# A change to a kernel

A Trainium2 kernel in Tile for eight cores. Each change is traced through the code before it is run; then its result is given, and at the end why.

## The inputs

From the reference program:

~~~python
D_MODEL = 1024
BATCH = 1
SEQ = 256
DEPTH = 2
CHUNK = 64
HEAD_DIM = 64
MIX_WIDTH = D_MODEL
A_WIDTH = 3 * MIX_WIDTH // 8
B_WIDTH = 3 * MIX_WIDTH // 8
LRU_WIDTH = MIX_WIDTH - A_WIDTH - B_WIDTH
A_HEADS = A_WIDTH // HEAD_DIM
A_KV_HEADS = 2
A_GROUP = A_HEADS // A_KV_HEADS
B_HEADS = B_WIDTH // HEAD_DIM
WINDOW = 128
WINDOW_CHUNKS = WINDOW // CHUNK
B_LEFT_CHUNKS = 8
B_BAND = (B_LEFT_CHUNKS + 1) * CHUNK
REL_CLIP = 256
LRU_BLOCKS = 4
LRU_BLOCK_W = LRU_WIDTH // LRU_BLOCKS
CONV_WIDTH = 4
LRU_C = 8.0
ROT_DIM = HEAD_DIM // 4
ROPE_THETA = 500000.0
N_MEM = 256
CROSS_HEADS = 4
CROSS_HEAD_DIM = D_MODEL // CROSS_HEADS
D_FF = ((8 * D_MODEL // 3 + 127) // 128) * 128
EPS = 1e-6
NEG_INF = -1e30
MIX_SIZES = [A_WIDTH, A_KV_HEADS * HEAD_DIM, A_KV_HEADS * HEAD_DIM,
             B_WIDTH, B_WIDTH, B_WIDTH,
             LRU_WIDTH, LRU_WIDTH]
MIX_IN = sum(MIX_SIZES)
MIX_SPLITS = [int(v) for v in np.cumsum(MIX_SIZES)[:-1]]
~~~

The reference program's inputs, by name, type and shape, before any split over the cores:

~~~text
x: bfloat16 [1, 256, 1024]
mem: bfloat16 [1, 256, 1024]
ffn1_norm: bfloat16 [2, 1024]
ffn1_w_in: bfloat16 [2, 1024, 5632]
ffn1_w_out: bfloat16 [2, 2816, 1024]
mix_norm: bfloat16 [2, 1024]
w_in: bfloat16 [2, 1024, 2304]
attn_sinks: bfloat16 [2, 6]
rel_bias: bfloat16 [2, 6, 513]
conv_w: bfloat16 [2, 4, 256]
conv_b: bfloat16 [2, 256]
rg_a_w: bfloat16 [2, 4, 64, 64]
rg_a_b: bfloat16 [2, 256]
rg_x_w: bfloat16 [2, 4, 64, 64]
rg_x_b: bfloat16 [2, 256]
lru_lambda: bfloat16 [2, 256]
group_norm: bfloat16 [2, 1024]
w_out: bfloat16 [2, 1024, 1024]
cross_norm: bfloat16 [2, 1024]
mem_norm: bfloat16 [2, 1024]
w_cq: bfloat16 [2, 1024, 1024]
w_ckv: bfloat16 [2, 1024, 2048]
w_co: bfloat16 [2, 1024, 1024]
ffn2_norm: bfloat16 [2, 1024]
ffn2_w_in: bfloat16 [2, 1024, 5632]
ffn2_w_out: bfloat16 [2, 2816, 1024]
final_norm: bfloat16 [1024]
~~~

## The kernel

This version passes the check below.

~~~python
import numpy as np
import ml_dtypes
from concourse import mybir
import concourse.bass as bass
from concourse.dve_ops import TENSOR_MUL_SAT
A = mybir.AluOpType
F = mybir.ActivationFunctionType
X = mybir.AxisListType.X
BF = mybir.dt.bfloat16
F32 = mybir.dt.float32
FR = mybir.dt.float32r
G8 = [list(range(8))]
EPS = 1e-6
NEG = -1e30
OFF = 4.0
DLY = 5.0
BGC = 1.5
LIM = 43.0
CORES = ("core_a", "core_b", "hbm")
PAIRS = ("core_a", "core_b")
def input_shard_spec():
    return {
        "ffn1_w_out": (None, CORES, None),
        "ffn2_w_out": (None, CORES, None),
        "w_out": (None, None, CORES),
        "w_cq": (None, None, PAIRS),
        "w_co": (None, PAIRS, None),
        "conv_w": (None, None, PAIRS),
        "conv_b": (None, PAIRS),
        "rg_a_w": (None, PAIRS, None, None),
        "rg_x_w": (None, PAIRS, None, None),
        "rg_a_b": (None, PAIRS),
        "rg_x_b": (None, PAIRS),
        "lru_lambda": (None, PAIRS),
    }
def _consts():
    bf = ml_dtypes.bfloat16
    ident = np.eye(128, dtype=np.float32)
    anti = ident[::-1].copy()
    ones = np.ones((128, 128), np.float32)
    blk = np.zeros((128, 128), np.float32)
    blk[:64, :64] = 1
    blk[64:, 64:] = 1
    rot = np.zeros((128, 128), np.float32)
    for d in range(8):
        rot[d + 8, d] = -1.0
        rot[d, d + 8] = 1.0
    half = 0.5 * ident
    ind = np.zeros((128, 128), np.float32)
    ind[0, :64] = 1
    ind[1, 64:] = 1
    cb = np.stack([ident, anti, ones, blk, rot, half, ind], axis=1).astype(bf)
    pos = np.arange(256, dtype=np.float64)
    inv = 500000.0 ** (-np.arange(0, 16, 2, dtype=np.float64) / 16)
    ang = pos[None, :] * inv[:, None]
    cs = np.concatenate([np.cos(ang), np.cos(ang)], 0)
    sn = np.concatenate([np.sin(ang), np.sin(ang)], 0)
    tab = np.stack([cs, sn], axis=1).astype(np.float32)
    m0 = np.zeros((2, 128), np.float32)
    m0[0, 64:] = NEG
    m1 = np.zeros((2, 256), np.float32)
    m1[0, 0:64] = NEG
    m1[0, 192:256] = NEG
    m1[1, 0:128] = NEG
    m = np.zeros((2, 2, 386), np.float32)
    m[:, :, 0:128] = m0[:, None, :]
    m[:, :, 129:385] = m1[:, None, :]
    return cb, tab, m.astype(bf)
def kernel(tc, ins, outs):
    nc = tc.nc
    V, S, PE, SY, GP = nc.vector, nc.scalar, nc.tensor, nc.sync, nc.gpsimd
    act = S.activation
    cb_np, tab_np, m0_np = _consts()
    cb_d = nc.inline_tensor(cb_np, name="c_mats")
    tab_d = nc.inline_tensor(tab_np, name="c_rope")
    m0_d = nc.inline_tensor(m0_np, name="c_m0")
    S.preload_act_table_set("natural_log_exp_and_others")
    pid = nc.sync.partition_id()
    pidt = nc.tensor.partition_id()
    headg = nc.gpsimd.partition_id() % 6
    tq = pidt % 2
    head = pid % 6
    kvg = head // 3
    blk = pid // 2
    from contextlib import ExitStack
    with ExitStack() as es:
        wp = es.enter_context(tc.sbuf_pool(name="wp", bufs=1))
        sp = es.enter_context(tc.sbuf_pool(name="sp", bufs=2))
        pp = es.enter_context(tc.psum_pool(name="pp", bufs=1))
        def W(shape, dt, name, tag=None, bufs=1):
            return wp.tile(shape, dt, name=name, tag=tag or name, bufs=bufs)
        def ps(shape, dt=F32):
            return pp.tile(shape, dt, name="ps", tag="ps", bufs=6)
        def psb(shape, dt=F32):
            return pp.tile(shape, dt, name="pb", tag="pb", bufs=2)
        def sb(shape, dt, tag, bufs=None):
            if bufs:
                return sp.tile(shape, dt, name=tag, tag=tag, bufs=bufs)
            return sp.tile(shape, dt, name=tag, tag=tag, bufs=2 if tag[:-1] in ("xT", "xs", "xb", "fx") else 1)
        cb = W([128, 7, 128], BF, "cb")
        SY.dma_start(out=cb[:], in_=cb_d[:, :, :])
        ident, anti, ones, blkones, rot, halfI, ind = (cb[:, i, :] for i in range(7))
        cr = W([128, 4, 128], FR, "cr")
        identF = W([128, 128], F32, "identF")
        identR, halfR, rotR, onesR = (cr[:, i, :] for i in range(4))
        xtm = W([128, 2, 1024], BF, "xtm", "tm")
        SY.dma_start(out=xtm[:], in_=ins["x"][0].rearrange("(t p) d -> p t d", p=128))
        xsm = W([128, 2, 128], BF, "xsm")
        SY.dma_start(out=xsm[:], in_=ins["x"][0][:, bass.ds(pid * 128, 128)].rearrange("(t p) d -> p t d", p=128))
        grow1 = W([16, 128], BF, "grow1")
        SY.dma_start(out=grow1[:], in_=ins["ffn1_norm"].rearrange("l (k p) -> (l k) p", p=128))
        epsb = W([128, 1], F32, "epsb")
        V.memset(epsb[:], EPS)
        V.tensor_copy(identR, ident)
        V.tensor_copy(identF[:], ident)
        V.tensor_copy(halfR, halfI)
        V.tensor_copy(rotR, rot)
        V.tensor_copy(onesR, ones)
        ln16 = W([128, 1], F32, "ln16")
        V.memset(ln16[:], float(np.log(1.0 / 16.0)))
        Wf, Wo, Wm, Wy, Wyc, Wq, Wkv, Wco = {}, {}, {}, {}, {}, {}, {}, {}
        def load_ffn(l, f):
            w = W([128, 8, 704], BF, f"wf{l}{f}", "wf", 2)
            src = ins[f"ffn{f}_w_in"][l]
            for c in range(2):
                kk = slice(c * 4, c * 4 + 4)
                for u in range(2):
                    SY.dma_start(
                        out=w[:, kk, u * 352:(u + 1) * 352],
                        in_=src[c * 512:(c + 1) * 512, bass.ds(pid * 352 + u * 2816, 352)].rearrange("(k p) f -> p k f", p=128))
                    if u and c == 0:
                        yield
            yield
            Wf[l, f] = w
            o = W([128, 3, 1024], BF, f"wo{l}{f}", "wo", 2)
            osrc = ins[f"ffn{f}_w_out"][l]
            SY.dma_start(out=o[:, 0:2, :], in_=osrc[0:256, :].rearrange("(k p) f -> p k f", p=128))
            SY.dma_start(out=o[0:96, 2, :], in_=osrc[256:352, :])
            Wo[l, f] = o
            yield
        def load_mix(l):
            w = W([128, 8, 512], BF, f"wm{l}", "wm", 1)
            src = ins["w_in"][l].rearrange("(k p) f -> p k f", p=128)
            offs = [head * 64, head * 64 + 640, kvg * 64 + 384, head * 64 + 1024, kvg * 64 + 512, head * 64 + 1408,
                    blk * 64 + 1792, blk * 64 + 2048]
            for i, o in enumerate(offs):
                SY.dma_start(out=w[:, :, i * 64:(i + 1) * 64], in_=src[:, :, bass.ds(o, 64)])
                if i % 2:
                    yield
            Wm[l] = w
            y = W([128, 6, 128], BF, f"wy{l}")
            wsrc = ins["w_out"][l]
            SY.dma_start(out=y[0:64, :, :], in_=wsrc[0:384, :].rearrange("(s d) f -> d s f", d=64))
            SY.dma_start(out=y[64:128, :, :], in_=wsrc[384:768, :].rearrange("(s d) f -> d s f", d=64))
            yc = W([64, 4, 128], BF, f"wyc{l}")
            SY.dma_start(out=yc[:], in_=wsrc[768:1024, :].rearrange("(s d) f -> d s f", d=64))
            Wy[l], Wyc[l] = y, yc
            yield
        def load_cross(l):
            q = W([128, 8, 256], BF, f"wq{l}", "wq", 1)
            SY.dma_start(out=q[:], in_=ins["w_cq"][l].rearrange("(k p) f -> p k f", p=128))
            yield
            kv = W([128, 8, 512], BF, f"wkv{l}", "wkv", 1)
            src = ins["w_ckv"][l].rearrange("(k p) f -> p k f", p=128)
            for u in range(2):
                SY.dma_start(out=kv[:, :, u * 256:(u + 1) * 256], in_=src[:, :, bass.ds(blk * 256 + u * 1024, 256)])
                yield
            co = W([128, 2, 1024], BF, f"wco{l}", "wco", 1)
            SY.dma_start(out=co[:], in_=ins["w_co"][l].rearrange("(k p) f -> p k f", p=128))
            Wq[l], Wkv[l], Wco[l] = q, kv, co
            yield
        grow = W([100, 128], BF, "grow")
        V.memset(grow[:], 0.0)
        for i, nm in ((1, "mix_norm"), (3, "mem_norm"), (2, "cross_norm"), (4, "ffn2_norm")):
            GP.dma_start(out=grow[i * 16:(i + 1) * 16, :], in_=ins[nm].rearrange("l (k p) -> (l k) p", p=128))
        lrow = W([16, 64], BF, "lrow")
        for l in range(2):
            GP.dma_start(out=lrow[l * 4:l * 4 + 4, :], in_=ins["conv_w"][l])
        for j, nm in enumerate(["conv_b", "rg_a_b", "rg_x_b", "lru_lambda"]):
            GP.dma_start(out=lrow[8 + 2 * j:10 + 2 * j, :], in_=ins[nm][:, :])
        wax2 = W([64, 2, 2, 64], BF, "wax2")
        GP.dma_start(out=wax2[:, :, 0, :], in_=ins["rg_a_w"][:, 0, :, :].rearrange("l c d -> c l d"))
        GP.dma_start(out=wax2[:, :, 1, :], in_=ins["rg_x_w"][:, 0, :, :].rearrange("l c d -> c l d"))
        wax = [wax2[:, l] for l in range(2)]
        tab = W([16, 2, 256], F32, "tab")
        GP.dma_start(out=tab[:], in_=tab_d[:, :, :])
        amt = W([2, 2, 386], BF, "amt")
        GP.dma_start(out=amt[:], in_=m0_d[:, :, :])
        sk = ins["attn_sinks"][:, :]
        for c in (128, 385):
            GP.dma_start(out=amt[:, :, c:c + 1], in_=bass.AP(sk.tensor, headg * 1, [[0, 2], [6, 2], [1, 1]]))
        am = [(amt[:, l, 0:129], amt[:, l, 129:386]) for l in range(2)]
        TB = []
        rb = ins["rel_bias"][:, :, :]
        for l in range(2):
            tb = W([128, 2, 128], BF, f"tb{l}")
            GP.dma_start(out=tb[:], in_=bass.AP(rb.tensor, headg * 513 + (l * 6 * 513 + 129), [[1, 128], [128, 2], [1, 128]]))
            TB.append(tb)
        gnr = ins["group_norm"]
        for o in range(2):
            for l in range(2):
                GP.dma_start(out=grow[80 + l * 10:86 + l * 10, o * 64:(o + 1) * 64], in_=gnr[l][o * 384:(o + 1) * 384].rearrange("(s d) -> s d", d=64))
        for l in range(2):
            GP.dma_start(out=grow[86 + l * 10:90 + l * 10, 0:64], in_=gnr[l][768:1024].rearrange("(s d) -> s d", d=64))
        late = {}
        def load_mem():
            late["m"] = mtm = W([128, 2, 1024], BF, "mtm", "tm")
            SY.dma_start(out=mtm[:], in_=ins["mem"][0].rearrange("(t p) d -> p t d", p=128))
            yield
        def load_fin():
            late["g"] = gfin = W([128, 1024], BF, "gfin", "wq", 1)
            SY.dma_start(out=gfin[:], in_=ins["final_norm"][:].partition_broadcast(128))
            yield
        LQ = [("f01", load_ffn(0, 1)), ("m0", load_mix(0)), ("mem", load_mem()), ("c0", load_cross(0)), ("f02", load_ffn(0, 2)),
              ("f11", load_ffn(1, 1)), ("m1", load_mix(1)), ("c1", load_cross(1)), ("f12", load_ffn(1, 2)), ("fin", load_fin())]
        loaded = {}
        now = [0.0]
        def ld(n=1, until=None):
            while LQ and (n > 0 if until is None else until not in loaded):
                try:
                    next(LQ[0][1])
                    n -= 1
                except StopIteration:
                    loaded[LQ.pop(0)[0]] = now[0]
        scr = W([1, 1], BF, "scr")
        scrf = W([1, 1], F32, "scrf")
        def token(tile):
            if not LQ:
                return
            a = tile[(slice(0, 1),) * 2] if len(tile.shape) == 2 else tile[0:1, 0, 0:1]
            if tile.dtype == BF:
                SY.dma_start(out=scr[:], in_=a)
            else:
                SY.dma_start(out=scrf[:], in_=a.bitcast(F32) if tile.dtype == FR else a)
            ld(1)
        ld(until="f01")
        ld(until="m0")
        gcol1 = W([128, 16], F32, "gcol1")
        p = psb([128, 16], BF)
        PE.transpose(p[:], grow1[:], ident[0:16, 0:16])
        V.tensor_copy(gcol1[:], p[:])
        gcol = W([128, 100], F32, "gcol")
        def gcol_setup():
            p = psb([128, 100], BF)
            PE.transpose(p[:], grow[:], ident[0:100, 0:100])
            V.tensor_copy(gcol[:], p[:])
            yield
        xT0 = []
        for t in range(2):
            xt = sb([128, 8, 128], BF, f"xT{t}")
            for hf in range(2):
                p = ps([128, 4, 128], BF)
                for k in range(4):
                    PE.transpose(p[:, k, :], xtm[:, t, (hf * 4 + k) * 128:(hf * 4 + k + 1) * 128], ident)
                (V.tensor_copy if hf else S.copy)(xt[:, hf * 4:hf * 4 + 4, :], p[:])
            xT0.append(xt)
        xs = []
        for t in range(2):
            p = ps([128, 128], BF)
            PE.transpose(p[:], xsm[:, t, :], ident)
            x0 = sb([128, 128], F32, f"xs{t}")
            V.tensor_copy(x0[:], p[:])
            xs.append(x0)
        def scale_rows(w, n, gc, col, width):
            for k in range(n):
                if k % 3 == 2:
                    act(w[:, k, 0:width], w[:, k, 0:width], F.Copy, scale=gc[:, col + k:col + k + 1])
                else:
                    V.tensor_scalar(w[:, k, 0:width], w[:, k, 0:width], gc[:, col + k:col + k + 1], None, A.mult)
                if k % 2:
                    yield
        def gather(t, src, tag, pat="R p f -> S p R f", parts=128, width=128, dt=BF, tok_src=None):
            dst = sb([parts, 8, width], dt, f"{tag}{t}")
            with tc.collective(replica_groups=G8, shared_outs=[dst[:]], sems=1, stream=f"h{t}") as cc:
                inc = cc.remote_dma_broadcast_einops(dst[:], src[:], remote_sem=cc.sems[0], repeat=pat)
                cc.wait_inc(cc.sems[0], inc, acquire=[dst[:]])
            if tag != "gc":
                token(tok_src or src)
            return dst
        def a2a(t, src, tag, width, dt=BF):
            dst = sb([128, 8, width], dt, f"{tag}{t}")
            with tc.collective(replica_groups=G8, shared_outs=[dst[:]], sems=1, stream=f"h{t}") as cc:
                inc = cc.remote_dma_broadcast_einops(dst[:], src[:], remote_sem=cc.sems[0], rearrange="R p S f -> S p R f")
                cc.wait_inc(cc.sems[0], inc, acquire=[dst[:]])
            token(src)
            return dst
        def squares(t, xT, n=8, parts=128, tag="sq"):
            sq = sb([parts, n, 128], BF, f"{tag}{t}")
            h = n // 2
            if xT.dtype == FR:
                xT = xT[:].bitcast(F32)
            act(sq[:, 0:h, :], xT[:, 0:h, :], F.Square)
            V.tensor_tensor(sq[:, h:n, :], xT[:, h:n, :], xT[:, h:n, :], A.mult)
            return sq
        def rstd(dst, src, d, parts, tag, bias=None):
            ln = dst if dst.dtype == F32 else sb([128, 128], F32, tag)[0:parts, 0:src.shape[-1]]
            act(ln, src, F.Ln, scale=1.0 / d, bias=epsb[0:parts, :])
            if bias is None:
                act(dst, ln, F.Exp, scale=-0.5)
            else:
                act(dst, ln, F.Exp, scale=-0.5, bias=bias)
        def rows(t, sq):
            p = ps([128, 128])
            for k in range(8):
                PE.matmul(p[:], ones, sq[:, k, :], start=k == 0, stop=k == 7)
            r = sb([128, 128], F32, f"rb{t}")
            rstd(r[:], p[:], 1024.0, 128, f"lnr{t}")
            return r
        def update(t, pacc, hl=False, g=True):
            xb = sb([128, 2, 128] if hl else [128, 128], BF, f"xh{t}" if hl else f"xb{t}")
            hi = xb[:, 0, :] if hl else xb[:]
            V.tensor_tensor(hi, pacc, xs[t][:], A.add)
            xn = sb([128, 128], F32, f"xs{t}")
            V.tensor_tensor(xn[:], pacc, xs[t][:], A.add)
            xs[t] = xn
            if not hl:
                return gather(t, xb, "xT") if g else None
            V.tensor_tensor(xb[:, 1, :], xn[:], hi, A.subtract)
            return gather(t, xb[:].rearrange("p a f -> p (a f)"), "fx", width=256, tok_src=xb)
        def sigmoid(dst, e):
            act(e, e, F.Ln, bias=1.0)
            act(dst, e, F.Exp, scale=-1.0)
        TW = [128, 128, 96]
        def split(hi, lo, src, scale=None):
            if scale is None:
                V.tensor_copy(hi, src)
                V.tensor_tensor(lo, src, hi, A.subtract)
            else:
                act(hi, src, F.Copy, scale=scale)
                V.scalar_tensor_tensor(lo, src, scale, hi, A.mult, A.subtract)
        def ffn(l, f, t, xT):
            w, o = Wf[l, f], Wo[l, f]
            hp = l == 0 and f == 1
            if hp:
                xin = [sb([128, 8, 128], BF, f"xT{t}"), sb([128, 8, 128], BF, f"fx{t}")]
                for k in range(8):
                    split(xin[0][:, k, :], xin[1][:, k, :], xT[:, k, :], gcol1[:, k:k + 1])
            elif l == 0:
                xin = [xT[:, :, 0:128], xT[:, :, 128:256]]
            else:
                xin = [xT]
            nx = len(xin)
            xq = xT if hp else xin[0]
            if hp:
                sq = sb([128, 8, 128], FR, f"gc{t}")
                for k in range(2):
                    act(sq[:, k * 4:k * 4 + 4, :], xq[:, k * 4:k * 4 + 4, :], F.Square)
            else:
                sq = squares(t, xq)
            pgu = []
            aT = []
            def chain(m):
                n = TW[m]
                h = sb([128, 128], F32, f"h{t}", 2)
                V.custom_op(TENSOR_MUL_SAT, out=h[0:n], in0=pgu[m][0:n, 0, :], in1=r[0:n], s0=1e30, s1=-LIM)
                e = sb([128, 128], F32, f"e{t}", 2)
                act(e[0:n], h[0:n], F.Exp, scale=-1.0)
                sigmoid(e[0:n], e[0:n])
                V.tensor_tensor(h[0:n], h[0:n], r[0:n], A.mult)
                V.tensor_tensor(h[0:n], pgu[m][0:n, 1, :], h[0:n], A.mult)
                a = sb([128, 2, 128], BF, f"aT{t}", 3)
                if hp:
                    V.tensor_tensor(h[0:n], h[0:n], e[0:n], A.mult)
                    split(a[0:n, 0, :], a[0:n, 1, :], h[0:n])
                else:
                    V.tensor_tensor(a[0:n, 0, :], h[0:n], e[0:n], A.mult)
                aT.append(a)
            for m in range(3):
                n = TW[m]
                pt = ps([128, 3, 128])
                pgu.append(pt)
                for u in range(2):
                    for k in range(8 * nx):
                        PE.matmul(pt[0:n, u, :], w[:, k // nx, u * 352 + m * 128:u * 352 + m * 128 + n], xin[k % nx][:, k // nx, :], start=k == 0, stop=k == 8 * nx - 1)
                if m == 0:
                    for k in range(8):
                        PE.matmul(pt[:, 2, :], onesR if hp else ones, sq[:, k, :], start=k == 0, stop=k == 7)
                    r = sb([128, 128], F32, f"rb{t}")
                    rstd(r[:], pt[:, 2, :], 1024.0, 128, f"lnr{t}")
                yield 0.9 * nx + (0.5 if m == 0 else 0)
                if m:
                    chain(m - 1)
            chain(2)
            na = 2 if hp else 1
            yield 1.5
            part = sb([128, 8, 128], FR if hp else BF, f"fx{t}")
            pos = [ps([128, 4, 128]) for _ in range(2)]
            for k in range(3):
                n = TW[k]
                for jj in range(8):
                    for b in range(na):
                        PE.matmul(pos[jj // 4][:, jj % 4, :], o[0:n, k, jj * 128:(jj + 1) * 128], aT[k][0:n, b, :],
                                  start=k == 0 and b == 0 and jj % 4 == 0, stop=k == 2 and b == na - 1, skip_group_check=True)
            S.copy(part[:, 0:4, :], pos[0][:])
            V.tensor_copy(part[:, 4:8, :], pos[1][:])
            rx = a2a(t, part, "fx", 128, FR if hp else BF)
            yield 4.5
            p = ps([128, 128])
            for r8 in range(8):
                PE.matmul(p[:], halfR if hp else halfI, rx[:, r8, :], start=r8 == 0, stop=r8 == 7)
            nxt = update(t, p[:], hl=hp)
            yield 3.5
            return nxt
        kT, vt, xrb, hlast = {}, {}, {}, {}
        lcol = W([64, 16], F32, "lcol")
        negc, negc2, dconv = [], [], []
        MT = [FR, BF]
        zero3 = W([64, 3], F32, "zero3")
        V.memset(zero3[:], 0.0)
        waxR = W([64, 2, 64], FR, "waxR")
        def lru_setup():
            V.tensor_copy(waxR[:], wax[0])
            wax[0] = waxR
            p = psb([64, 16], BF)
            PE.transpose(p[:], lrow[:], ident[0:16, 0:16])
            V.tensor_copy(lcol[:], p[:])
            for l in range(2):
                y = W([64, 1], F32, f"spy{l}")
                V.tensor_scalar(y[:], lcol[:, 14 + l:15 + l], -1.0, None, A.mult)
                c = W([64, 1], F32, f"spc{l}")
                V.tensor_scalar(c[:], y[:], LIM, None, A.min)
                act(c[:], c[:], F.Exp)
                act(c[:], c[:], F.Ln, bias=1.0)
                n1 = W([64, 1], F32, f"negc{l}")
                V.tensor_tensor(n1[:], c[:], y[:], A.max)
                V.tensor_scalar(n1[:], n1[:], -8.0, None, A.mult)
                n2 = W([64, 1], F32, f"negcc{l}")
                V.tensor_scalar(n2[:], n1[:], 2.0, None, A.mult)
                negc.append(n1)
                negc2.append(n2)
                d = W([64, 4, 64], MT[l], f"dconv{l}")
                for j in range(4):
                    V.tensor_scalar(d[:, j, :], ident[0:64, 0:64], lcol[:, l * 4 + j:l * 4 + j + 1], None, A.mult)
                dconv.append(d)
                kT[l] = W([128, 256], MT[l], f"kT{l}")
                xrb[l] = W([64, 259], MT[l], f"xrb{l}")
                V.tensor_copy(xrb[l][:, 0:3], zero3[:])
                V.memset(TB[l][0:64, 0, 0:64], NEG)
                yield
        def softmax(t, p, L, Lk, tag, dt=BF):
            nm = sb([128, 1], F32, f"nm{tag}{t}")
            V.tensor_reduce(nm[:], p[:, 0:L], X, A.max, negate=True)
            pr = sb([128, 257], F32 if dt == FR else BF, f"pr{tag}{t}")
            sm = sb([128, 1], F32, f"sm{tag}{t}")
            act(pr[:, 0:L], p[:, 0:L], F.Exp, bias=nm[:], accum_out=sm[:])
            yield
            V.reciprocal(sm[:], sm[:])
            V.tensor_scalar(pr[:, 0:Lk], pr[:, 0:Lk], sm[:], None, A.mult)
            pt = ps([128, 2, 128], F32 if dt == FR else BF)
            n = Lk // 128
            for i in range(n):
                PE.transpose(pt[:, i, :], pr[:, i * 128:(i + 1) * 128], identF[:] if dt == FR else ident)
            yield
            pT = sb([128, 2, 128], dt, f"pT{tag}{t}")
            V.tensor_copy(pT[:, 0:n, :], pt[:, 0:n, :])
            return pT
        def par(*gens):
            live = list(gens)
            while live:
                for g in list(live):
                    try:
                        next(g)
                    except StopIteration:
                        live.remove(g)
                yield 1.0
        def mix(l, t, xT):
            dt = MT[l]
            hp = l == 0
            rf = (lambda a: a.bitcast(F32)) if hp else (lambda a: a)
            w = Wm[l]
            if hp:
                xh, xl = xT[:, :, 0:128], xT[:, :, 128:256]
                terms = [(w[0], xh), (w[0], xl), (w[1], xh)]
            else:
                xh = xT
                terms = [(w, xT)]
            n3 = 8 * len(terms)
            st = lambda i: dict(start=i == 0, stop=i == n3 - 1)
            sq = squares(t, xh)
            pqk = ps([128, 3, 128])
            for i in range(2):
                for k in range(n3):
                    ww, xx = terms[k // 8]
                    PE.matmul(pqk[:, i, :], ww[:, k % 8, i * 128:(i + 1) * 128], xx[:, k % 8, :], **st(k))
                if i == 0:
                    for k in range(8):
                        PE.matmul(pqk[:, 2, :], ones, sq[:, k, :], start=k == 0, stop=k == 7)
                    r = sb([128, 128], F32, f"rb{t}")
                    rstd(r[:], pqk[:, 2, :], 1024.0, 128, f"lnr{t}")
                yield 0.45 * len(terms)
            pl = ps([64, 2, 128])
            for i in range(2):
                for k in range(n3):
                    ww, xx = terms[k // 8]
                    PE.matmul(pl[:, i, :], ww[:, k % 8, 384 + i * 64:448 + i * 64], xx[:, k % 8, :], **st(k))
                yield 0.45 * len(terms)
            pv = ps([128, 132])
            for k in range(8):
                PE.matmul(pv[:, 128:129], sq[:, k, :], ones[:, 0:1], start=k == 0, stop=k == 7)
            for k in range(n3):
                ww, xx = terms[k // 8]
                PE.matmul(pv[:, 0:128], xx[:, k % 8, :], ww[:, k % 8, 256:384], **st(k))
            tok = slice(t * 128, (t + 1) * 128)
            q = sb([128, 128], dt, f"q{t}")
            V.scalar_tensor_tensor(q[:], pqk[:, 0, :], 0.125, r[:], A.mult, A.mult)
            V.tensor_tensor(kT[l][:, tok], pqk[:, 1, :], r[:], A.mult)
            xr = xrb[l]
            V.tensor_tensor(xr[:, 3 + t * 128:131 + t * 128], pl[:, 0, :], r[0:64], A.mult)
            g = sb([64, 128], F32, f"gt{t}")
            V.tensor_tensor(g[:], pl[:, 1, :], r[0:64], A.mult)
            rc = sb([128, 1], F32, f"rc{t}")
            rstd(rc[:], pv[:, 128:129], 1024.0, 128, f"lnc{t}")
            v = sb([128, 128], dt, f"vt{l}{t}", 1)
            act(v[:], pv[:, 0:128], F.Copy, scale=rc[:])
            vt[l, t] = v
            yield 0.45 * len(terms)
            Lk = 128 * (t + 1)
            res = {}
            def headB():
                pb = ps([128, 256])
                for kt in range(t + 1):
                    PE.matmul(pb[:, kt * 128:(kt + 1) * 128], TB[l][:, t - kt, :], anti, start=True, stop=False, skip_group_check=True)
                    PE.matmul(pb[:, kt * 128:(kt + 1) * 128], q[64:128, :], kT[l][64:128, kt * 128:(kt + 1) * 128], start=False, stop=True, skip_group_check=True)
                res["b"] = yield from softmax(t, pb, Lk, Lk, "b", dt)
                yield
            def headA():
                prt = ps([16, 2, 128])
                ro = (rotR if hp else rot)[0:16, 0:16]
                PE.matmul(prt[:, 0, :], ro, q[0:16, :], start=True, stop=True)
                PE.matmul(prt[:, 1, :], ro, kT[l][0:16, tok], start=True, stop=True)
                rt = sb([16, 2, 128], F32, f"rt{t}")
                for i in range(2):
                    V.tensor_tensor(rt[:, i, :], prt[:, i, :], tab[:, 1, tok], A.mult)
                for i, dst in enumerate((q[0:16, :], kT[l][0:16, tok])):
                    V.tensor_tensor(dst, rf(dst), tab[:, 0, tok], A.mult)
                    V.tensor_tensor(dst, rf(dst), rt[:, i, :], A.add)
                pa = ps([128, 257])
                PE.matmul(pa[:, 0:Lk + 1], ind[0:2, :], am[l][t], start=True, stop=False, skip_group_check=True)
                PE.matmul(pa[:, 0:Lk], q[0:64, :], kT[l][0:64, 0:Lk], start=False, stop=True, skip_group_check=True)
                res["a"] = yield from softmax(t, pa, Lk + 1, Lk, "a", dt)
                yield
            def lru():
                pcv = ps([64, 128])
                for j in range(4):
                    PE.matmul(pcv[:], dconv[l][:, j, :], xr[:, t * 128 + j:t * 128 + j + 128], start=j == 0, stop=j == 3)
                xc = sb([64, 128], dt, f"xc{t}")
                act(xc[:], pcv[:], F.Identity, bias=lcol[:, 8 + l:9 + l])
                pri = ps([64, 2, 128])
                for i in range(2):
                    PE.matmul(pri[:, i, :], wax[l][:, i, :], xc[:], start=True, stop=True)
                z = sb([64, 3, 128], F32, f"z{t}")
                g2 = sb([64, 128], F32, f"g2{t}")
                V.tensor_tensor(g2[:], g[:], g[:], A.mult)
                V.tensor_scalar(g2[:], g2[:], 0.044715 * 1.5957691216057308, 1.5957691216057308, A.mult, A.add)
                V.custom_op(TENSOR_MUL_SAT, out=z[:, 2, :], in0=g2[:], in1=g[:], s0=1e30, s1=-LIM)
                for i in range(2):
                    V.tensor_scalar(z[:, i, :], pri[:, i, :], lcol[:, 10 + 2 * i + l:11 + 2 * i + l], -LIM, A.add, A.max)
                act(z[:], z[:], F.Exp, scale=-1.0)
                yield
                act(z[:], z[:], F.Ln, bias=1.0)
                act(z[:], z[:], F.Exp, scale=-1.0)
                yield
                av = sb([64, 128], F32, f"av{t}")
                act(av[:], z[:, 0, :], F.Exp, scale=negc[l][:])
                a2 = sb([64, 128], F32, f"a2{t}")
                act(a2[:], z[:, 0, :], F.Exp, scale=negc2[l][:])
                iu = sb([64, 128], F32, f"iu{t}")
                V.tensor_tensor(iu[:], z[:, 1, :], rf(xc[:]), A.mult)
                V.tensor_tensor(g[:], g[:], z[:, 2, :], A.mult)
                V.tensor_scalar(a2[:], a2[:], 1.0 - 2.0 ** -24, None, A.min)
                yield
                act(a2[:], a2[:], F.Ln, scale=-1.0, bias=1.0)
                act(a2[:], a2[:], F.Exp, scale=0.5)
                V.tensor_tensor(iu[:], iu[:], a2[:], A.mult)
                hs = sb([64, 128], F32, f"hs{t}")
                init = 0.0 if t == 0 else hlast[l][:, 127:128]
                V.tensor_tensor_scan(hs[:], av[:], iu[:], init, A.mult, A.add)
                hlast[l] = hs
                yc = sb([64, 128], F32 if hp else BF, f"yc{t}")
                V.tensor_tensor(yc[:], g[:], hs[:], A.mult)
                res["yc"] = yc
                yield
            yield from par(headB(), headA(), lru())
            py = ps([128, 128])
            for kt in range(t + 1):
                PE.matmul(py[0:64, :], vt[l, kt][:, 0:64], res["a"][:, kt, :], start=kt == 0, stop=kt == t)
            for kt in range(t + 1):
                PE.matmul(py[64:128, :], vt[l, kt][:, 64:128], res["b"][:, kt, :], start=kt == 0, stop=kt == t)
            ydt = F32 if hp else BF
            yab = sb([128, 128], ydt, f"yab{t}")
            S.copy(yab[:], py[:])
            gc = gather(t, res["yc"], "gc", parts=64, dt=ydt)
            gab = gather(t, yab, "fx", dt=ydt)
            yield 3.0
            sqa = sb([128, 8, 128], BF, f"sq{t}")
            sqc = sb([64, 4, 128], BF, f"sqc{t}")
            act(sqc[:], gc[:].rearrange("p (s two) f -> p s two f", two=2)[:, :, 0, :], F.Square)
            act(sqa[:, 0:3, :], gab[:, 0:3, :], F.Square)
            V.tensor_tensor(sqa[:, 3:6, :], gab[:, 3:6, :], gab[:, 3:6, :], A.mult)
            pr2 = ps([128, 2, 128])
            for s in range(4):
                PE.matmul(pr2[0:64, 1, :], ones[0:64, 0:64], sqc[:, s, :], start=s == 0, stop=s == 3)
            for s in range(6):
                PE.matmul(pr2[:, 0, :], blkones, sqa[:, s, :], start=s == 0, stop=s == 5)
            rab = sb([128, 2, 128], F32 if hp else BF, f"rab{t}")
            rstd(rab[0:64, 1, :], pr2[0:64, 1, :], 256.0, 64, f"lna{t}")
            rstd(rab[:, 0, :], pr2[:, 0, :], 384.0, 128, f"lna{t}")
            yn = sb([128, 8, 128], dt, f"fx{t}")
            ync = sb([64, 4, 128], dt, f"ync{t}")
            po = ps([128, 128])
            for s in range(4):
                c = 80 + l * 10 + 6 + s
                V.scalar_tensor_tensor(ync[:, s, :], gc[:, 2 * s, :], gcol[0:64, c:c + 1], rab[0:64, 1, :], A.mult, A.mult)
                PE.matmul(po[:], Wyc[l][:, s, :], ync[:, s, :], start=s == 0, stop=False)
            for s in range(6):
                c = 80 + l * 10 + s
                V.scalar_tensor_tensor(yn[:, s, :], gab[:, s, :], gcol[:, c:c + 1], rab[:, 0, :], A.mult, A.mult)
                PE.matmul(po[:], Wy[l][:, s, :], yn[:, s, :], start=False, stop=s == 5)
            nxt = update(t, po[:], hl=True)
            yield 6.0
            return nxt
        memT = W([128, 8, 256], BF, "memT")
        rm = W([128, 256], F32, "rm")
        MM, U = {}, {}
        def mem_setup():
            for t in range(2):
                for hf in range(2):
                    p = psb([128, 4, 128], BF)
                    for k in range(4):
                        kk = hf * 4 + k
                        PE.transpose(p[:, k, :], late["m"][:, t, kk * 128:(kk + 1) * 128], ident)
                    (V.tensor_copy if hf else S.copy)(memT[:, hf * 4:hf * 4 + 4, t * 128:(t + 1) * 128], p[:])
                    yield
            p = psb([128, 256])
            for k in range(8):
                sq = sb([128, 256], FR, "pra0", 1)
                V.tensor_tensor(sq[:], memT[:, k, :], memT[:, k, :], A.mult)
                PE.matmul(p[:], onesR, sq[:], start=k == 0, stop=k == 7)
            act(rm[:], p[:], F.Ln, scale=1.0 / 1024, bias=epsb[:])
            act(rm[:], rm[:], F.Exp, scale=-0.5)
            yield
        def cross_setup(l):
            mg = W([128, 2, 8, 256], BF, f"mg{l}", "wmr", 1)
            for k in range(8):
                c = 48 + l * 8 + k
                split(mg[:, 0, k, :], mg[:, 1, k, :], memT[:, k, :], gcol[:, c:c + 1])
                if k % 2:
                    yield
            kh = sb([128, 2, 2, 256], BF, "KT", 1)
            vT = sb([128, 2, 2, 256], BF, "vT", 1)
            for d in range(2):
                p = psb([128, 256])
                for k in range(16):
                    PE.matmul(p[:], Wkv[l][:, k // 2, d * 128:(d + 1) * 128], mg[:, k % 2, k // 2, :], start=k == 0, stop=k == 15)
                kf = sb([128, 256], F32, "prb0", 1)
                V.tensor_tensor(kf[:], p[:], rm[:], A.mult)
                split(kh[:, 0, d, :], kh[:, 1, d, :], kf[:])
                yield
            for d in range(2):
                p = psb([128, 256])
                for k in range(16):
                    PE.matmul(p[:], Wkv[l][:, k // 2, 256 + d * 128:256 + (d + 1) * 128], mg[:, k % 2, k // 2, :], start=k == 0, stop=k == 15)
                kf = sb([128, 256], F32, "prb0", 1)
                V.tensor_tensor(kf[:], p[:], rm[:], A.mult)
                split(vT[:, 0, d, :], vT[:, 1, d, :], kf[:])
                yield
            wqt = W([128, 2, 1024], BF, f"wqt{l}", "tm", 1)
            for d in range(2):
                for hf in range(2):
                    p = psb([128, 4, 128], BF)
                    for k in range(4):
                        PE.transpose(p[:, k, :], Wq[l][:, hf * 4 + k, d * 128:(d + 1) * 128], ident)
                    (V.tensor_copy if hf else S.copy)(wqt[:, d, hf * 512:(hf + 1) * 512], p[:].rearrange("p k f -> p (k f)"))
                    yield
            mm = W([128, 2, 8, 256], BF, f"MM{l}", "MM", 1)
            for k in range(8):
                p = psb([128, 256])
                for d in range(4):
                    PE.matmul(p[:], wqt[:, d // 2, k * 128:(k + 1) * 128], kh[:, d % 2, d // 2, :], start=d == 0, stop=d == 3)
                c = 32 + l * 8 + k
                split(mm[:, 0, k, :], mm[:, 1, k, :], p[:], gcol[:, c:c + 1])
                if k % 2:
                    yield
            u = W([128, 2, 2, 1024], BF, f"U{l}", "U", 1)
            for m in range(2):
                for c in range(2):
                    p = psb([128, 512])
                    for d in range(4):
                        PE.matmul(p[:], vT[:, d % 2, d // 2, m * 128:(m + 1) * 128], Wco[l][:, d // 2, c * 512:(c + 1) * 512], start=d == 0, stop=d == 3)
                    cs = slice(c * 512, (c + 1) * 512)
                    S.copy(u[:, 0, m, cs], p[:])
                    if l == 0:
                        V.tensor_tensor(u[:, 1, m, cs], p[:], u[:, 0, m, cs], A.subtract)
                    yield
            MM[l], U[l] = mm, u
            yield
        def cross(l, t, xT):
            xh, xl = xT[:, :, 0:128], xT[:, :, 128:256]
            sq = squares(t, xh)
            mm = MM[l]
            pl = ps([128, 256])
            for i, (xx, b) in enumerate(((xh, 0), (xl, 0), (xh, 1))):
                for k in range(8):
                    PE.matmul(pl[:], xx[:, k, :], mm[:, b, k, :], start=i == 0 and k == 0, stop=i == 2 and k == 7)
            pc = ps([128, 1])
            for k in range(8):
                PE.matmul(pc[:], sq[:, k, :], ones[:, 0:1], start=k == 0, stop=k == 7)
            rc = sb([128, 1], F32, f"crc{t}")
            rstd(rc[:], pc[:], 1024.0, 128, f"lnx{t}", bias=ln16[:])
            yield 1.8
            nm = sb([128, 1], F32, f"cnm{t}")
            V.tensor_reduce(nm[:], pl[:], X, A.max, negate=True)
            V.tensor_tensor(nm[:], nm[:], rc[:], A.mult)
            pr = sb([128, 256], BF, f"cpr{t}")
            sm = sb([128, 1], F32, f"csm{t}")
            act(pr[:], pl[:], F.Exp, bias=nm[:], scale=rc[:], accum_out=sm[:])
            yield 0.8
            V.reciprocal(sm[:], sm[:])
            V.tensor_scalar(pr[:], pr[:], sm[:], None, A.mult)
            pt = ps([128, 2, 128], BF)
            for i in range(2):
                PE.transpose(pt[:, i, :], pr[:, i * 128:(i + 1) * 128], ident)
            yield 0.8
            pT = sb([128, 2, 128], BF, f"cpT{t}")
            V.tensor_copy(pT[:], pt[:])
            hp = l == 0
            part = sb([128, 8, 64], FR, f"fx{t}") if hp else sb([128, 8, 64], BF, f"fx{t}")
            nu = 2 if hp else 1
            for hf in range(2):
                po = ps([128, 4, 64])
                for j in range(4):
                    jj = hf * 4 + j
                    for m in range(2 * nu):
                        PE.matmul(po[:, j, :], U[l][:, m // 2, m % 2, jj * 128:(jj + 1) * 128], pT[:, m % 2, bass.ds(tq * 64, 64)], start=m == 0, stop=m == 2 * nu - 1)
                (V.tensor_copy if hf else S.copy)(part[:, hf * 4:hf * 4 + 4, :], po[:])
            rx = a2a(t, part, "fx", 64, FR if hp else BF)
            yield 3.5
            p = ps([128, 2, 64])
            for s in range(2):
                for h in range(4):
                    PE.matmul(p[:, s, :], identR if hp else ident, rx[:, 2 * h + s, :], start=h == 0, stop=h == 3)
            pf = p[:].rearrange("p s f -> p (s f)")
            nxt = update(t, pf, hl=l == 0)
            yield 3.0
            return nxt
        def prep_mix0():
            lo = Wm[0]
            hi = W([128, 8, 512], BF, "wmh", "wmr", 1)
            for k in range(8):
                split(hi[:, k, :], lo[:, k, :], lo[:, k, :], gcol[:, 16 + k:17 + k])
                yield
            Wm[0] = (hi, lo)
            wyr, wycr = W([128, 6, 128], FR, "wyr"), W([64, 4, 128], FR, "wycr")
            S.copy(wyr[:], Wy[0][:])
            S.copy(wycr[:], Wyc[0][:])
            Wy[0], Wyc[0] = wyr, wycr
            yield
        def scale_rows2(key, gc, col):
            yield from scale_rows(Wf[key], 8, gc, col, 704)
        def scale_m1():
            yield from scale_rows(Wm[1], 8, gcol, 24, 512)
        def half(t):
            xT = xT0[t]
            for l in range(2):
                for st, fn in enumerate((lambda l, t, x: ffn(l, 1, t, x), mix, cross, lambda l, t, x: ffn(l, 2, t, x))):
                    need(l * 4 + st)
                    xT = yield from fn(l, t, xT)
            yield from final(t, xT)
        def final(t, xT):
            p = ps([128, 8, 128], BF)
            for k in range(8):
                PE.transpose(p[:, k, :], xT[:, k, :], ident)
            pf = p[:].rearrange("p k f -> p (k f)")
            sc = sb([128, 1024], BF, f"sq{t}")
            ms = sb([128, 1], F32, f"fms{t}")
            act(sc[:], pf, F.Square, accum_out=ms[:])
            mr = sb([128, 1], F32, f"fmr{t}")
            rstd(mr[:], ms[:], 1024.0, 128, "lnf")
            o = sb([128, 1024], BF, f"fx{t}")
            V.scalar_tensor_tensor(o[:], pf, mr[:], late["g"][:], A.mult, A.mult)
            SY.dma_start(out=outs[0][0, t * 128:(t + 1) * 128, :], in_=o[:])
            yield
        tasks = [(1, "m0", gcol_setup()), (1, "m0", lru_setup()), (1, "m0", prep_mix0()), (2, "mem", mem_setup()), (2, "c0", cross_setup(0)),
                 (3, "f02", scale_rows2((0, 2), gcol, 64)), (4, "f11", scale_rows2((1, 1), gcol1, 8)),
                 (5, "m1", scale_m1()), (6, "c1", cross_setup(1)), (7, "f12", scale_rows2((1, 2), gcol, 72))]
        def step():
            ld(until=tasks[0][1])
            try:
                next(tasks[0][2])
            except StopIteration:
                tasks.pop(0)
        def need(stage):
            ld(until=["f01", "m0", "c0", "f02", "f11", "m1", "c1", "f12"][stage])
            while tasks and tasks[0][0] <= stage:
                step()
        vt_ = [8.0, 8.0 + OFF]
        bgt = 0.0
        loaded["f01"], loaded["m0"] = 8.0, 17.0
        halves = [half(0), half(1)]
        live = [0, 1]
        while live:
            h = min(live, key=lambda i: vt_[i])
            now[0] = vt_[h]
            while tasks and bgt <= now[0] and tasks[0][1] in loaded and loaded[tasks[0][1]] + DLY <= now[0]:
                step()
                bgt = max(bgt, now[0] - 3.0) + BGC
            try:
                vt_[h] += next(halves[h]) or 0.5
            except StopIteration:
                live.remove(h)
~~~

## The check

Each version is built for the chip and then run in the instruction-level simulator with its race detector on. The run must end, and the outputs must be finite and agree with the reference within bounds. A version can fail by a data race, a semaphore race, a deadlock, NaN or inf, wrong values, a read of memory that it has not written, or a refusal by the build. The simulator fills memory that was never written with NaN and refuses most reads of bytes that still belong to an earlier tile. Tile gives a tile its slot at its first write; tiles of one tag take their slots in the order in which the code first writes them, while other ready work may be reordered; a deadlock over slots is found when the kernel is built.

## Change 1, to the kernel above

~~~diff
--- before.py
+++ after.py
@@ -97,6 +97,8 @@
             if bufs:
                 return sp.tile(shape, dt, name=tag, tag=tag, bufs=bufs)
             return sp.tile(shape, dt, name=tag, tag=tag, bufs=2 if tag[:-1] in ("xT", "xs", "xb", "fx") else 1)
+        ET = mybir.EngineType
+        es.enter_context(tc.manual_schedule(engines={ET.PE, ET.DVE, ET.Activation, ET.SP}))
         cb = W([128, 7, 128], BF, "cb")
         SY.dma_start(out=cb[:], in_=cb_d[:, :, :])
         ident, anti, ones, blkones, rot, halfI, ind = (cb[:, i, :] for i in range(7))
@@ -235,6 +237,7 @@
             ld(1)
         ld(until="f01")
         ld(until="m0")
+        ld(until="c0")
         gcol1 = W([128, 16], F32, "gcol1")
         p = psb([128, 16], BF)
         PE.transpose(p[:], grow1[:], ident[0:16, 0:16])
@@ -633,7 +636,7 @@
                     yield
             p = psb([128, 256])
             for k in range(8):
-                sq = sb([128, 256], FR, "pra0", 1)
+                sq = sb([128, 256], F32, "mkf", 1)[:].bitcast(FR)
                 V.tensor_tensor(sq[:], memT[:, k, :], memT[:, k, :], A.mult)
                 PE.matmul(p[:], onesR, sq[:], start=k == 0, stop=k == 7)
             act(rm[:], p[:], F.Ln, scale=1.0 / 1024, bias=epsb[:])
@@ -652,7 +655,7 @@
                 p = psb([128, 256])
                 for k in range(16):
                     PE.matmul(p[:], Wkv[l][:, k // 2, d * 128:(d + 1) * 128], mg[:, k % 2, k // 2, :], start=k == 0, stop=k == 15)
-                kf = sb([128, 256], F32, "prb0", 1)
+                kf = sb([128, 256], F32, "mkf", 1)
                 V.tensor_tensor(kf[:], p[:], rm[:], A.mult)
                 split(kh[:, 0, d, :], kh[:, 1, d, :], kf[:])
                 yield
@@ -660,7 +663,7 @@
                 p = psb([128, 256])
                 for k in range(16):
                     PE.matmul(p[:], Wkv[l][:, k // 2, 256 + d * 128:256 + (d + 1) * 128], mg[:, k % 2, k // 2, :], start=k == 0, stop=k == 15)
-                kf = sb([128, 256], F32, "prb0", 1)
+                kf = sb([128, 256], F32, "mkf", 1)
                 V.tensor_tensor(kf[:], p[:], rm[:], A.mult)
                 split(vT[:, 0, d, :], vT[:, 1, d, :], kf[:])
                 yield
@@ -795,7 +798,7 @@
                 step()
         vt_ = [8.0, 8.0 + OFF]
         bgt = 0.0
-        loaded["f01"], loaded["m0"] = 8.0, 17.0
+        loaded.update(f01=8.0, m0=17.0, mem=18.0, c0=20.0)
         halves = [half(0), half(1)]
         live = [0, 1]
         while live:
~~~

### Trace

1. Hunks in order.
 - `tc.manual_schedule(engines={PE, DVE, Activation, SP})` fixes the queue order on four engines; Pool stays out.
 - `ld(until="c0")` emits the mem and c0 loads at the start (tags `tm`, `wq`, `wkv`, `wco`).
 - `sq` in `mem_setup` moves from tag `pra0` to `mkf`, F32 viewed as FR, [128,256].
 - Both `kf` tiles move from `prb0` to `mkf`.
 - `loaded.update(f01=8, m0=17, mem=18, c0=20)` changes when background tasks start.

2. `mkf` legality. `V.tensor_tensor(sq[:], ...)` writes through an FR view and the matmul reads that same view, so writer and reader agree on dtype. The tag has one slot: write k+1 waits for matmul k, which precedes it. `kf` writes come after `mem_setup`, since tasks run one by one. DVE and PE hold these in code order, with no cycle.

3. Space, one new tag of 1024 B per partition. `wp` large tiles sum to 119658 B. Each half in `sp` takes 42760 B (`fx` 8192, `xT` 4096, `gc` 4096, others), so 85520; `KT` and `vT` add 4096, `mkf` 1024. That makes 210298. Padding of small tiles to 32 B adds about 1318, giving 211616. The Trainium skill gives 224 KiB less 16 KiB of scratch, about 208 KiB. It fits by about 1.2 KiB.

4. Early `mtm` load: `tm` has one slot and `xtm` owns it, while the transposes of `xtm` are written later. Does SP close a cycle? SP stops at `mtm` until those PE transposes finish. They need `cb`, `xtm`, PSUM slots and copies, and all their DMAs precede `mtm` on SP. SP resumes; the c0 tags have no earlier owner.

5. Tag `wmr`: `wmh` is read by both halves of `mix(0, ...)`, then `mg0` takes the slot. If `mg0`'s split is written before half 1's projections, DVE and ACT stall for good. Run the clock: half 0 is at 8, 10.3, 12.1, 13.9, 15.4, 19.9, 23.4; half 1 runs 4 later. At 23.4 three steps run (`bgt` 24.9), then `need(1)` finishes the stage-1 tasks.

6. `mem_setup` has five yields plus its end: steps at 26.1, 27.4, 28.75, 30.1, 31.15, 32.8. After the sixth, `bgt` is 33.9. Half 1 then emits its last projection (`pv`) at 32.8. The first `cross_setup(0)` step comes at 34.15. So every read of `wmh` precedes `mg0`.

7. In-order loads on SP by token: tokens 1-3 feed f02, 4-6 f11, 7-11 m1, 12-15 c1, 16-18 f12, 19 fin.
 - Token 4 is half 1's update at 23.9; half 1 read `wf01` and `wo01` by 19.4.
 - Token 7 is at 39.15; the last read of `wm0` is at 32.8.
 - Token 12 is at 55.05; `cross_setup(0)` was forced by 44.15.
 - Token 16 is at 69.95; `wf02` and `wo02` were last read by 65.45.
 Each slot wait points backward in the code.

8. Token 19 (78.65) writes `gfin` over `wq1`, whose transposes come later: c1 counts as loaded at 69.95, so its setup starts after 74.95. This wait points forward. Behind it on SP stands token 20, reading half 1's `xb` from the ffn update at 82.65. `xb1` has two slots; the tile needing that slot belongs to `ffn12`'s update, after `need(6)` has emitted the setup. The cycle does not form through tokens. The engine that issues `remote_dma_broadcast_einops` is not visible; were it SP, this would matter. Nothing printed puts it there.

9. PSUM: `ps` has six slots. A half holds at most two across a yield (`pgu`, or `pqk` and `pl`, or the two heads' `pt`) and three within the `pv` segment, so five together. Within the head and LRU round, `pb`, `prt`, `pa`, `pcv`, `pri` are each consumed in the segment that writes them. Slots come from a free pool, so the long-held `pqk` of half 1 blocks no rotation. `psb` tiles of tasks are consumed before their yield.

10. `MM` and `U` for layer 1 are written after 74.95, while half 1 last reads layer 0's `U` at 51.55. `hlast` from half 0 is emitted at 33.15, before half 1's scan. Backward again.

11. Weighing: values are unchanged and semaphores remain generated. The riskiest access is `mg0` over `wmh` under fixed order; `tasks` pacing plus half 1's `pv` at 32.8 closes it by one step. The forward `gfin` wait and the thin space margin leave doubt. The forecast is a pass.

Verdict before the run: it passes the check (chance of passing: 70 in 100).

### Result

The version passed the check.

## Why change 1 passed

A near version deadlocked:

~~~text
concourse.bass_interp.DeadlockException: Deadlock detected!
Tile pra0_1114 (needed by I-1115, InstTensorTensor from kernel.py::639) is waiting for a slot of tag 'pra0' (without tag= or offset=, a tile's tag is its name) of pool 'sp' (bufs=1); all of that tag's slots are held by pra0_1092.
If the tiles on a line above must be live at the same time, raise bufs= for their tag or give some of them another tag.
Core 0, ins I-1116, InstMatmult from kernel.py::640 deadlocked waiting for instruction I-1115, InstTensorTensor from kernel.py::639 to complete in instruction I-1116
[cut]
~~~

From that version to this one:

~~~diff
--- before.py
+++ after.py
@@ -238,4 +238,5 @@
         ld(until="f01")
         ld(until="m0")
+        ld(until="c0")
         gcol1 = W([128, 16], F32, "gcol1")
         p = psb([128, 16], BF)
@@ -636,5 +637,5 @@
             p = psb([128, 256])
             for k in range(8):
-                sq = sb([128, 256], FR, "pra0", 1)
+                sq = sb([128, 256], F32, "mkf", 1)[:].bitcast(FR)
                 V.tensor_tensor(sq[:], memT[:, k, :], memT[:, k, :], A.mult)
                 PE.matmul(p[:], onesR, sq[:], start=k == 0, stop=k == 7)
@@ -655,5 +656,5 @@
                 for k in range(16):
                     PE.matmul(p[:], Wkv[l][:, k // 2, d * 128:(d + 1) * 128], mg[:, k % 2, k // 2, :], start=k == 0, stop=k == 15)
-                kf = sb([128, 256], F32, "prb0", 1)
+                kf = sb([128, 256], F32, "mkf", 1)
                 V.tensor_tensor(kf[:], p[:], rm[:], A.mult)
                 split(kh[:, 0, d, :], kh[:, 1, d, :], kf[:])
@@ -663,5 +664,5 @@
                 for k in range(16):
                     PE.matmul(p[:], Wkv[l][:, k // 2, 256 + d * 128:256 + (d + 1) * 128], mg[:, k % 2, k // 2, :], start=k == 0, stop=k == 15)
-                kf = sb([128, 256], F32, "prb0", 1)
+                kf = sb([128, 256], F32, "mkf", 1)
                 V.tensor_tensor(kf[:], p[:], rm[:], A.mult)
                 split(vT[:, 0, d, :], vT[:, 1, d, :], kf[:])
@@ -798,5 +799,5 @@
         vt_ = [8.0, 8.0 + OFF]
         bgt = 0.0
-        loaded["f01"], loaded["m0"] = 8.0, 17.0
+        loaded.update(f01=8.0, m0=17.0, mem=18.0, c0=20.0)
         halves = [half(0), half(1)]
         live = [0, 1]
~~~

The weak place is step 5 of `mem_setup`, where `sq` and the `onesR` matmuls are written. By the trace's clock, half 0 enters its first head round at 30.15. There `headA` writes its `pr` of tag `pra0` with `act(pr[:, 0:L], ...)` and yields. The fifth `mem_setup` step runs at 31.15, before half 0 resumes with `V.tensor_scalar(pr...)` and `PE.transpose`.

In the near version `sq` has tag `pra0`, with one slot. Its DVE write waits for a slot whose last readers stand later on DVE and PE, behind the `sq` multiply and its matmul. `manual_schedule` fixes both queues, so nothing can pass. The message names tag `pra0`, holder `pra0_1092` and I-1116 waiting for I-1115. The holder is half 0's `pr`: if tiles and instructions are numbered together in code order from 1092, then `sm`, its `act`, the first segment of `lru` and the tile `p` of `mem_setup` take 1093 to 1113, and the first `sq` is 1114. The tag `mkf` removes the sharing, and its earlier owners are all released earlier in the code.

Load timing did not cause it. Without the load hunks, `mem` is recorded at 19.4, ready at 24.4, and steps still start at 26.1. Before the change no fixed order existed, so ready transposes could be reordered ahead. The rule comes from the code and the message. The deadlock is a build refusal, so no program reaches a chip.

The trace in hindsight. The forecast was right. Steps 5 and 6 decided it, with the clock that also places the fifth `mem_setup` step at 31.15. The trace never placed that step against half 0's `pr`: step 2 checks `mkf` for dtype and order but not why `pra0` would fail, and step 11 ranks `mg0` over `wmh` as riskiest. Its times, token numbers and byte sums recount. Step 8's issuing engine rested on a guess. The pass settles the `gfin` wait, the space margin and the `mtm` early load for the simulator; the chip is not run.

To carry over. When a change fixes engine order in code that interleaves generators, list each one-slot tag shared by a background task and a main stage, and check whether the task's write falls between the other tile's write and its last reader.
